# A change to a kernel

A Trainium2 kernel in raw Bass. Each change is traced through the code before it is run; then its result is given, and at the end why.

## The inputs

From the reference program:

~~~python
D_MODEL = 2048
BATCH = 1
SEQ = 512
DEPTH = 1
CHUNK = 64
Q_BLOCK = 128
ROPE_THETA = 10000.0
EPS = 1e-6
MIX_WIDTH = D_MODEL
HEAD_DIM = 128
A_WIDTH = MIX_WIDTH // 2
B_WIDTH = MIX_WIDTH - A_WIDTH
A_HEADS = A_WIDTH // HEAD_DIM
B_HEADS = B_WIDTH // HEAD_DIM
IDX_HEADS = 16
IDX_DIM = 64
TOPK_MAX = 256
SPLITS = (A_WIDTH, A_WIDTH, A_WIDTH, A_WIDTH, IDX_HEADS * IDX_DIM, IDX_DIM, IDX_HEADS,
          B_WIDTH, B_WIDTH, B_WIDTH, B_WIDTH)
N_IN = sum(SPLITS)
DEPTH_2 = 2
SB_HEADS = 8
SB_HEAD_DIM = 128
SB_WIDTH = SB_HEADS * SB_HEAD_DIM
POOL_WINDOWS = (2, 4, 8, 16)
POOL_GROUPS = len(POOL_WINDOWS)
POOL_WIDTH = D_MODEL - SB_WIDTH
POOL_GROUP_DIM = POOL_WIDTH // POOL_GROUPS
MIX_WIDTH_2 = SB_WIDTH + POOL_WIDTH
EVEN_IN = 4 * SB_WIDTH + 2 * POOL_WIDTH
BLOCK_Q = 128
RWKV_HEAD_DIM = 64
RWKV_HEADS = D_MODEL // RWKV_HEAD_DIM
DECAY_LORA = 96
ICLR_LORA = 96
GN_EPS = 64e-5
L2_EPS = 1e-12
LN_EPS = 1e-5
DEEPNORM_ALPHA = (2 * DEPTH_2) ** 0.25
def setup_inputs(seed=0):
    out = dict(first_inputs(seed))
    for name, value in second_inputs(seed + 1).items():
        if name != "x":
            out[name + "_2"] = value
    return out
def setup_inputs(seed=0):
    import zlib
    import numpy as np
    out = dict(_drawn_inputs(seed))
    spreads = {}
    factors = {'ada_b': 4.129,
     'norm_g': 8.0,
     'q_norm_g': 8.0,
     'k_norm_g': 8.0,
     'idx_k_norm_g': 8.0,
     'hgrn_lb_logits': 8.0,
     'hgrn_norm_g': 8.0,
     'ev_pool_scale_2': 4.14,
     'od_w1_2': 8.0,
     'od_w2_2': 8.0,
     'od_a0_2': 8.0,
     'od_k_k_2': 36.091,
     'od_k_a_2': 6.318,
     'od_gn_w_2': 6.85,
     'od_gn_b_2': 25.707}
    for name, (base, spread) in spreads.items():
        noise = np.random.default_rng([zlib.crc32(name.encode()), seed]).standard_normal(out[name].shape)
        drawn = base * np.exp(spread * noise) if base else spread * noise
        out[name] = jnp.asarray(drawn.astype(out[name].dtype))
    for name, factor in factors.items():
        out[name] = (out[name] * factor).astype(out[name].dtype)
    return out
~~~

## The kernel

This version passes the check below. Parts that the changes do not touch are left out, as marked.

~~~python
import math
from contextlib import ExitStack
import numpy as np
import concourse.bass as bass
from concourse import mybir
F32 = mybir.dt.float32
F32R = mybir.dt.float32r
I32 = mybir.dt.int32
ACT = mybir.ActivationFunctionType
ALU = mybir.AluOpType
AX = mybir.AxisListType
P = 128
SEQ = 512
D = 2048
KT = D // P
TB = SEQ // P
LORA = 96
# ... lines 18 to 21 left out
HEADS = 8
HD = 128
IDX_HEADS, IDX_DIM, N_SEL = 16, 64, 128
CH = 64
# ... lines 26 to 28 left out
PAIRS = KT
# ... lines 30 to 46 left out
G_RW = G_LORA + 1
G_OUT3 = G_RW + 16
# ... lines 49 to 76 left out
def done(G):
    return SLOTS * (G + 1) + KEY_SLOTS
KEY_KT = KT // KEY_SLOTS
KEY_AT = SLOTS - 1
def wait(eng, sem, value):
    if not isinstance(value, int) or value > 0:
        eng.wait_ge(sem, value)
def tile(buf, i):
    return buf[:, bass.ds(i * SEQ, SEQ)]
def build(nc, xT, positions, cols_d, mats_d, causal_i_d, rows_d, band_d, wpool_d, lora_d, lora1_d, kw_d, ada_d, gate_d, w_d, out):
    ctx = ExitStack()
    with ctx:
# ... lines 89 to 93 left out
        rkvg_d = nc.dram_tensor("rkvg_scratch", (4, KT, P, SEQ), F32).ap()
        rates_d = nc.dram_tensor("rates_scratch", (KT, 2, P, SEQ), F32).ap()
        facts_d = nc.dram_tensor("factors_scratch", (4, KT, P, SEQ), F32).ap()
        n_d = nc.dram_tensor("blocks_scratch", (2, CH * DIAG), F32).ap()
        y_d = nc.dram_tensor("solved_scratch", (2, CH * DIAG), F32).ap()
        at = (nc.sbuf_base + 31) // 32 * 32
        WS = sb("WS", [P, (2 * KT + 4 * SKT) * SEQ])
# ... lines 101 to 112 left out
        WK = sb("WK", [P, NWK * SEQ])
        TBL = sb("TBL", [P, CAUSAL + 4 * SEQ])
# ... lines 115 to 163 left out
        slot_done = sem("slot_done")
# ... lines 165 to 168 left out
        xl_ready = sem("xl_ready")
# ... lines 170 to 172 left out
        S = {}
        def s(name):
            if name not in S:
                S[name] = sem(name)
            return S[name]
# ... lines 178 to 1161 left out
                nc.vector.tensor_tensor(SP_LO, sp, SP_HI.bitcast(F32), ALU.subtract).then_inc(sk("sp"), 1)
# ... lines 1163 to 1272 left out
        TBL_R = placed("TBL_R", [P, 6 * SEQ], TBL_AT)
        TWA = TBL[0:LORA, 4 * SEQ:6 * SEQ]
        TWA_HI, TWA_LO = TBL_R[0:LORA, 2 * SEQ:4 * SEQ], TBL_R[0:LORA, 4 * SEQ:6 * SEQ]
        LW_IN = lambda w: WK[0:LORA, 4 * SEQ:4 * SEQ + w]
# ... lines 1277 to 1279 left out
        RATE_PAIRS = {0: range(0, 3), 1: range(3, 6), 2: range(6, 8), 4: range(8, 11), 5: range(11, 14), 6: range(14, 16)}
        KEY_PAIRS = {8: range(0, 3), 9: range(3, 6), 10: range(6, 9), 12: range(9, 12), 13: range(12, 14),
# ... lines 1282 to 1284 left out
        RATES_IN, RATES_OUT = 16 * len(RATE_PAIRS), 16 * PAIRS
        U_KEY, U_R, U_A, U_KK, U_SQ, U_HI = range(6)
        IN_KK, IN_HI, IN_NORM, IN_K2, IN_BHI, IN_BONUS = range(6)
        IN_SQ, IN_LO, IN_FACTORS, IN_BLO = range(4)
        def unit(i, u, rounded=False):
            wk_i = 4 + 6 * i + u
            if wk_i < NWK:
                return (WK_R if rounded else WK)[:, wk_i * SEQ:(wk_i + 1) * SEQ]
            return (TBL_R if rounded else TBL)[:, (wk_i - 16) * SEQ:(wk_i - 15) * SEQ]
# ... lines 1294 to 1296 left out
        def key_act_done(n, kind, i):
            return PAIRS + 6 * KEY_PAIRS[n][0] + kind * len(KEY_PAIRS[n]) + i + 1
        def key_dve_done(n, kind, i):
# ... lines 1300 to 1321 stand in the diff
                    at, to = slice(j * w + i * P, j * w + (i + 1) * P), spare(n)[:, 2 * (i % 2) + j, :]
                    th, tl = (a[:, j * SEQ:(j + 1) * SEQ] for a in (TWA_HI, TWA_LO))
# ... lines 1324 to 1326 left out
                m.then_inc(s("prep_products"), 1)
            if k == 3:
                pe.wait_ge(s("prep_act"), pairs[-1] + 1)
        def rate_act(act, n, k):
            pairs = RATE_PAIRS[n]
            np_, w = len(pairs), P * len(pairs)
            if k == 0:
# ... lines 1334 to 1342 stand in the diff
                nc.scalar.activation(wk(12 + 2 * i), spare(n)[:, 2 * (i % 2), :], ACT.Sigmoid, bias=col("w0", q))
                nc.scalar.activation(wk(13 + 2 * i), spare(n)[:, 2 * (i % 2) + 1, :], ACT.Sigmoid, bias=col("a0", q)
# ... lines 1345 to 1354 stand in the diff
        def rate_store(pool, n):
# ... lines 1356 to 1373 stand in the diff
            for i in range(len(KEY_PAIRS[n])):
                pe.wait_ge(s("prep_dve"), key_dve_done(n, IN_LO, i))
                nc.tensor.matmul(spare(n)[:, i, :], ONES64, unit(i, U_HI, True), start=True, stop=False)
                m = nc.tensor.matmul(spare(n)[:, i, :], ONES64, unit(i, U_SQ, True), start=False, stop=True)
            m.then_inc(s("prep_products"), 1)
        def key_bonus_pe(pe, n):
            for i in range(len(KEY_PAIRS[n])):
                pe.wait_ge(s("prep_dve"), key_dve_done(n, IN_BLO, i))
                nc.tensor.matmul(spare(n)[:, i, :], ONES64, unit(i, U_HI, True), start=True, stop=False)
                m = nc.tensor.matmul(spare(n)[:, i, :], ONES64, unit(i, U_KEY, True), start=False, stop=True)
# ... lines 1384 to 1390 stand in the diff
                for i in range(len(pairs)):
                    act.wait_ge(s("prep_dve"), key_dve_done(n, IN_SQ, i))
                    A(unit(i, U_HI, True), unit(i, U_SQ), ACT.Copy).then_inc(s("prep_act"), 1)
            elif k == 2:
                act.wait_ge(s("prep_products"), key_pe_done(n, 0))
# ... lines 1396 to 1398 left out
                for i in range(len(pairs)):
                    A(unit(i, U_HI), unit(i, U_HI), ACT.Exp, scale=-0.5, bias=SC[:, 4:5]).then_inc(s("prep_act"), 1)
                for i, q in enumerate(pairs):
                    A(unit(i, U_SQ), unit(i, U_A), ACT.Identity, scale=col("k_a", q), bias=OMKA[:, q:q + 1]
                      ).then_inc(s("prep_act"), 1)
# ... lines 1404 to 1410 left out
        def key_dve(dve, n, k):
            pairs, V, STT = KEY_PAIRS[n], nc.vector.tensor_tensor, nc.vector.scalar_tensor_tensor
# ... lines 1413 to 1446 left out
        def ws(i, n=1):
            buf, first = ((WS, 0) if i < 48 else (X, 48) if i < 64 else (RAW[0], 64) if i < 68 else (GATE[i - 68], i)
                          if i < 70 else (WK, 54))
            return buf[:, (i - first) * SEQ:(i - first + n) * SEQ]
# ... lines 1451 to 1454 left out
        tok = lambda a, r, m, h: a[rows(r), (2 * m + h) * CH:(2 * m + h + 1) * CH]
# ... lines 1456 to 1461 left out
        each = lambda name: mat(name)[:, 0:CH].unsqueeze(1).to_broadcast([P, 2 * TB, CH]).rearrange(
            "p (b m) n -> p b m n", b=2)
        def kept(q):
            return 10 * ((q + 2) % 3)
        T_VT, T_DT, T_ET, T_KT, T_R1, T_RD, T_RE, T_RR, T_GS, T_BV = range(10)
        T_K, T_N, T_KE, T_Y, T_F, T_P, T_Q, T_X, T_W, T_N5, T_N6, T_GG, T_S, T_REFF = (
            30, 32, 33, 34, 36, 38, 39, 40, 41, 42, 43, 44, 45, 46)
        T_B, T_EN, T_O2, T_SOLVE, T_EB = 52, 53, 57, 60, 63
        T_BP, T_EBP, T_D, T_E = 68, 68, 69, 70
        AKK = lambda q: ws(54 + q % 2)
        LOGW = lambda q: TBL[:, SEQ:2 * SEQ] if q % 2 else ws(62)
# ... lines 1473 to 1480 stand in the diff
        DEC = lambda q: SMALL[:, 80 + 8 * (q % 3):88 + 8 * (q % 3)]
        RSET = TBL[:, 0:SEQ]
        SOLVE_IN = [ws(T_SOLVE)[:, b * 256:(b + 1) * 256].rearrange("p (j i) -> p j i", i=BASE16) for b in range(2)]
        SOLVED = ws(T_SOLVE + 1)[:, 0:P].rearrange("p (c i) -> p c i", i=BASE16)
# ... lines 1485 to 1491 stand in the diff
        def token_done(q, i):
            return 4 * q + (1, 2, 3, 4)[i] if q == 0 else 4 * q + (2, 3, 1, 4)[i]
        def token_copied(q, i):
            return (1, 2, 3, 4)[i] if q == 0 else 5 * q + (1, 3, 0, 4)[i]
        def r1_copied(q):
            return min(5 * q + 7, 5 * PAIRS)
# ... lines 1498 to 1522 stand in the diff
        def by_block(a):
            return a.rearrange("(x y) -> x y", y=DIAG)[:, 0:BASE16 * CH].rearrange("x (j i) -> x j i", i=CH)[
                :, :, 0:BASE16]
        def sp_blocks_out(sp, q):
            sp.wait_ge(wv("nt_sb"), q + 1)
            for r in range(2):
                sp.dma_start(by_row(n_d[q % 2], r), ws(N_OF(q))[rows(r)].rearrange("p (z i) -> p z i", i=CH)
                             ).then_inc(wv("n_out"), 16)
        def sp_blocks_in(sp, q):
            sp.wait_ge(wv("n_out"), 32 * (q + 1))
            for g in range(2):
                sp.dma_start(SOLVE_IN[q % 2][rows(g)], by_block(n_d[q % 2])).then_inc(wv("n_in"), 16)
        def sp_levels(sp, q):
            wait(sp, wv("w"), 2 * q)
            for l, w in ((5, 16), (6, 32)):
# ... lines 1538 to 1544 stand in the diff
                sp.dma_start(by_block(y_d[v % 2])[:, g:BASE16:2, :], SOLVED[rows(g)]).then_inc(wv("y_out"), 16)
        def sp_solved_back(sp, v):
            sp.wait_ge(wv("y_out"), 32 * (v + 1))
            for r in range(2):
                sp.dma_start(YT(v)[rows(r)].rearrange("p (z i) -> p z i", i=CH), by_row(y_d[v % 2], r)
                             ).then_inc(wv("y_in"), 16)
        def at(p, f, first=0):
# ... lines 1552 to 1564 stand in the diff
            nc.gpsimd.tensor_copy(ws(T_SOLVE + 1)[:, 0:P], mat("solve_init"))
            pool.wait_ge(wv("n_in"), 32 * (v + 1))
# ... lines 1567 to 1574 left out
            m.then_inc(wv("solved"), 1)
# ... lines 1576 to 1579 left out
        def pe_token(pe, src, b):
            for m in range(TB):
                i = nc.tensor.transpose(bank(b)[:, m * P:(m + 1) * P], ws(src)[:, m * P:(m + 1) * P], mat("ident"))
            i.then_inc(wv("tok"), 1)
        def pe_token_d(pe, q):
            pe.wait_ge(wv("factors"), 3 * q + 1)
            if q:
                pe.wait_ge(wv("tok_sb"), token_copied(q, 2))
            pe_token(pe, T_D, token_bank(q, 0))
        def pe_token_k(pe, q):
            if q:
                pe.wait_ge(wv("tok_sb"), r1_copied(q - 1))
            pe_token(pe, K_OF(q), 1)
        def pe_token_e(pe, q):
            pe.wait_ge(wv("factors"), 3 * q + 3)
# ... lines 1595 to 1601 stand in the diff
                                     mat("center64"), start=True, stop=True)
            i.then_inc(wv("tok"), 1)
        def pe_pairs(pe, q, lhs, b, done):
            for m in range(TB):
                for r in range(2):
                    for h in range(2):
                        c = 2 * m + r
                        i = nc.tensor.matmul(bank(b + h)[rows(r), m * P:(m + 1) * P], chan(ws(lhs), h, c),
                                             both(RR_OF(q), K_OF(q), rows(h), c * CH), start=True, stop=True)
# ... lines 1611 to 1617 stand in the diff
        def pe_r1(pe, q):
            pe.wait_ge(wv("masked"), 3 * q + 2)
            for m in range(TB):
                for h in range(2):
                    for r in range(2):
                        i = nc.tensor.matmul(tok(bank(1), r, m, h), tok(ws(T_KE), r, m, h),
                                             tok(ws(kept(q) + T_VT), r, m, h), start=True, stop=True)
# ... lines 1625 to 1634 stand in the diff
                        i = nc.tensor.matmul(tok(bank(4), r, m, h), tok(ws(T_N6 if l else T_N5), r, m, h),
                                             tok(ws(T_X), r, m, h), start=True, stop=True)
            i.then_inc(wv("w"), 1)
        def pe_level_y(pe, v, l):
            pe.wait_ge(wv("w_sb"), 2 * v + l + 1)
            for m in range(TB):
                for h in range(2):
                    for r in range(2):
                        i = nc.tensor.matmul(tok(bank(4 if l else 5), r, m, h), tok(ws(T_W), r, m, h),
# ... lines 1644 to 1652 stand in the diff
                    for r in range(2):
                        z = (m % 2) * 2 + h
                        i = nc.tensor.matmul(bank(f)[rows(r), z * P:(z + 1) * P], tok(YT(t), r, m, h),
                                             both(kept(t) + T_KT, kept(t) + T_R1, rows(r), (2 * m + h) * CH),
# ... lines 1657 to 1662 stand in the diff
                    for r in range(2):
                        i = nc.tensor.matmul(bank(6 + r)[rows(h), m * P:(m + 1) * P], tok(ws(T_P), r, m, h),
                                             both(kept(t) + T_DT, kept(t) + T_RD, rows(r), (2 * m + h) * CH),
                                             start=True, stop=True)
            i.then_inc(wv("products"), 1)
        def pe_sums(pe, t, b, first, second, done):
# ... lines 1669 to 1677 left out
            i.then_inc(done, 1)
        def pe_gg(pe, t):
            k = kept(t)
# ... lines 1681 to 1687 stand in the diff
            return ws(T_GG)[:, 0:CH] if c == 1 else ws(T_S)[:, c * CH:(c + 1) * CH]
# ... lines 1689 to 1704 left out
        def first_pe(pe, k):
            if k == 1:
                pe.wait_ge(evac_a, G_OUT3 - 1)
                pe.wait_ge(evac_d, G_OUT3 - 1)
# ... lines 1709 to 1714 left out
        def first_between_pe(pe, n):
            if n == 0:
                pe_token_e(pe, 0)
# ... lines 1718 to 1745 stand in the diff
        def act_decay(act, q):
            act.wait_ge(wv("sums"), 2 * q + 1)
            A(ws(T_EB), ws(T_B), ACT.Exp, scale=-SIG_SUM).then_inc(wv("exps"), 1)
        def act_decay_before(act, q):
            act.wait_ge(wv("sums"), 2 * q + 2)
            A(ws(T_EBP), ws(T_BP), ACT.Exp, scale=-SIG_SUM).then_inc(wv("exps"), 1)
        def act_growth(act, q):
            act.wait_ge(wv("sums"), 2 * q + 1)
            A(ws(T_EN), ws(T_B), ACT.Exp, scale=SIG_SUM).then_inc(wv("exps"), 1)
        def act_chunk_decay(act, q):
# ... lines 1756 to 1762 stand in the diff
            act.wait_ge(wv("tok"), token_done(q, i))
            A(ws(kept(q) + dst), bank(b), ACT.Copy).then_inc(wv("tok_sb"), 1)
        def act_r1(act, q):
            act.wait_ge(wv("r1"), q + 1)
            A(ws(kept(q) + T_R1), bank(1), ACT.Copy, scale=-1.0).then_inc(wv("tok_sb"), 1)
        def act_level(act, v, l):
            act.wait_ge(wv("w"), 2 * v + l + 1)
            A(ws(T_W), bank(4), ACT.Copy).then_inc(wv("w_sb"), 1)
        def act_pq(act, t):
            act.wait_ge(wv("pq"), 2 * t + 2)
# ... lines 1773 to 1777 left out
        def act_oa(act, t):
            act.wait_ge(wv("oa"), t + 1)
            wait(act, wv("done"), t - 1)
            A(by_parity(ws(T_O(t))), banks(2)[:, :, 0:SEQ // 2].rearrange("p b (m n) -> p b m n", n=CH),
              ACT.Copy).then_inc(wv("oa_sb"), 1)
        def act_out_square(act, t):
            act.wait_ge(wv("o"), t + 1)
            A(ws(T_O2), ws(T_O(t)), ACT.Square).then_inc(wv("osq"), 1)
# ... lines 1786 to 1788 left out
        def act_out_exp(act, t):
            act.drain()
            A(ws(T_O2), ws(T_O2), ACT.Exp, scale=-0.5).then_inc(wv("ors"), 1)
        def first_act(act, k):
# ... lines 1793 to 1797 left out
            elif k == 2:
# ... lines 1799 to 1801 left out
                act_token(act, 0, 2)
# ... lines 1803 to 1829 stand in the diff
            dve.drain()
            V(ws(T_BP), ws(T_B), LOGW(q), ALU.subtract).then_inc(wv("sums"), 1)
        def dve_rr(dve, q):
            dve.wait_ge(wv("exps"), exp_done(q, EXP_DECAY))
            V(ws(RR_OF(q)), src(q, T_R), ws(T_EB), ALU.mult)
        def dve_d(dve, q):
            dve.wait_ge(wv("exps"), exp_done(q, EXP_GROWTH))
            if q:
                dve.wait_ge(wv("nt"), q)
                dve.wait_ge(wv("tok"), token_done(q - 1, 0))
# ... lines 1840 to 1848 stand in the diff
            V(by_head(ws(kept(q) + T_RD)), quarter(2, 0), each("incl_each"), ALU.mult).then_inc(wv("masked"), 1)
        def dve_ke(dve, q):
            dve.wait_ge(wv("bt"), q + 1)
            V(by_head(ws(T_KE)), quarter(6, CH), each("strict_each"), ALU.mult).then_inc(wv("masked"), 1)
        def dve_re(dve, q):
            V(by_head(ws(kept(q) + T_RE)), quarter(6, 0), each("incl_each"), ALU.mult).then_inc(wv("masked"), 1)
        def dve_bv(dve, q):
            V(ws(kept(q) + T_BV), BONUS(q), src(q, T_V), ALU.mult).then_inc(wv("bv"), 1)
# ... lines 1857 to 1859 left out
        def dve_level_y(dve, v, l):
            dve.wait_ge(wv("yup"), 2 * v + l + 1)
            m = V(YT(v), YT(v), bank(4 if l else 5), ALU.subtract)
            if l:
                m.then_inc(wv("inverse"), 1)
        def dve_level_x(dve, v):
            dve.drain()
            nc.vector.transpose(ws(T_X), YT(v)).then_inc(wv("inverse"), 1)
# ... lines 1868 to 1881 left out
        def dve_hop(dve, t, c):
            dve.wait_ge(wv("hop"), 7 * t + c)
            STT(state(c + 1), bank(6 + c % 2)[:, 0:CH], DEC(t)[:, c:c + 1], ws(T_GG)[:, c * CH:(c + 1) * CH],
                ALU.mult, ALU.add).then_inc(wv("st"), 1)
        def dve_out(dve, t):
            dve.wait_ge(wv("hop"), 7 * t + 7)
            dve.wait_ge(wv("oa_sb"), t + 1)
            V(ws(T_O(t))[:, CH:], ws(T_O(t))[:, CH:], bank(0)[:, CH:], ALU.add).then_inc(wv("o"), 1)
        def dve_out_scale(dve, t):
            dve.wait_ge(wv("ors"), t + 1)
            STT(ws(T_O(t)), ws(T_O(t)), col("gn_w", t), ws(T_O2), ALU.mult, ALU.mult)
        def dve_out_shift(dve, t):
# ... lines 1894 to 1900 stand in the diff
            if k == 1:
# ... lines 1902 to 1907 left out
            elif k == 2:
                dve.wait_ge(slot_done, done(G_OUT3 - 1) - 1)
# ... lines 1910 to 1912 left out
        def dve_split_part(dve, j):
            wait(dve, wh_ready, slot(G_OUT3, 0) + 1)
            m = nc.vector.tensor_tensor(WL[0][:, j, :], narrow(RAW[0], GC)[:, j, :], WH[0][:, j, :].bitcast(F32), ALU.subtract)
# ... lines 1916 to 1955 stand in the diff
        def _(sp):
# ... lines 1957 to 1995 left out
                w_load(G)
# ... lines 1997 to 2006 stand in the diff
            for k in range(2):
                w_load_g(k)
            sp.wait_ge(s("rk_stored"), 16 * 13)
# ... lines 2010 to 2042 stand in the diff
            for k in range(SLOTS):
                w_load_last(k)
            sp.wait_ge(wv("done"), PAIRS)
# ... lines 2046 to 2120 left out
        def _(pe):
# ... lines 2122 to 2166 left out
            def pe_out_ln(G0, l):
# ... lines 2168 to 2171 left out
                for g in range(1, 4):
                    pe_group(pe, G0 + g, bank=(PJ, AB)[g % 2], ago=1,
                             steps=lambda k: ln_mean_pe(pe, l, g, k),
                             between=(lambda n, m: ln_between_pe(pe, l, n, m)) if g == 3 else None,
                             each=(lambda k, i: ln_each_pe(pe, l, k, i)) if g == 3 else None)
# ... lines 2177 to 2187 left out
            for k in range(SLOTS - 1):
                pe.wait_ge(xl_ready, KT + SKT * (k + 1))
# ... lines 2190 to 2194 left out
            with pe.Fori(1, HEADS) as h:
                pe_group(pe, G_EVA + h, steps=lambda k: sb_pe(pe, h - 1, k),
                         between=lambda n, m: n == 1 and sb_pe(pe, h - 1, "later"))
            pe_group(pe, G_POOL, steps=lambda k: sb_pe(pe, HEADS - 1, k),
                     between=lambda n, m: n == 1 and sb_pe(pe, HEADS - 1, "later"))
            with pe.Fori(1, 4) as g:
                pe_group(pe, G_POOL + g, steps=lambda k: pool_pe(pe, g - 1, k))
# ... lines 2202 to 2216 stand in the diff
            pe.wait_ge(evac_d, G_OUT3)
            for t in range(-3, PAIRS):
# ... lines 2219 to 2221 left out
        def _(act):
# ... lines 2223 to 2329 left out
            for n in range(15):
                beside = n in RATE_PAIRS or n in KEY_PAIRS
                if n == 11:
                    act.wait_ge(s("prep_out"), RATES_OUT + 64 * KEY_PAIRS[12][0])
# ... lines 2334 to 2337 left out
            def last_refill_act(tiles):
                for kt in tiles:
                    act.wait_ge(wv("done"), kt + 1)
# ... lines 2341 to 2353 stand in the diff
            act_split(act, G_OUT3, 1)
# ... lines 2355 to 2357 left out
            act.wait_ge(wv("done"), PAIRS - 1)
# ... lines 2359 to 2366 left out
        def _(dve):
# ... lines 2368 to 2564 left out
            for n in range(15):
                beside = n in RATE_PAIRS or n in KEY_PAIRS
                dve_group(dve, G_RW + n, rw_dve(dve, n, (PJ, AB)[n % 2]) if n < 12 else lambda: None, early=beside,
                          steps=(lambda k: rate_dve(dve, n, k)) if n in RATE_PAIRS else (lambda k: key_dve(dve, n, k))
                          if n in KEY_PAIRS else lambda k: k < SLOTS and mix_dve(dve, 6 + n // 4, k))
# ... lines 2570 to 2580 stand in the diff
                dve_group(dve, G_OUT3 + g, out_dve(dve, 8 + g, 4 * g, 3, (PJ, AB)[g % 2], G_OUT3 + g),
# ... lines 2582 to 2637 left out
    w_in, ev, at = np.asarray(w_in)[0], np.asarray(ev_w_in_2)[0], 0
# ... lines 2639 to 2693 left out
~~~

## The check

Each version is built for the chip and then run in the instruction-level simulator with its race detector on. The run must end, and the outputs must be finite and agree with the reference within bounds. A version can fail by a data race, a semaphore race, a deadlock, NaN or inf, wrong values, a read of memory that it has not written, or a refusal by the build. The simulator fills memory that was never written with NaN and refuses most reads of bytes that still belong to an earlier tile.

## Change 1, to the kernel above

~~~diff
--- before.py
+++ after.py
@@ -1300,22 +1300,22 @@
             return 4 * KEY_PAIRS[n][0] + kind * len(KEY_PAIRS[n]) + i + 1
         def key_pe_done(n, bonus):
             return PAIRS + 2 * list(KEY_PAIRS).index(n) + 1 + bonus
-        def rate_load(sp, n):
+        def rate_load(act, n):
             pairs = RATE_PAIRS[n]
             w = P * len(pairs)
-            sp.wait_ge(xl_ready, KT * (6 + n // 4))
-            wait(sp, s("prep_act"), pairs[0])
-            sp.dma_start(LW_IN(2 * w).rearrange("p (j n) -> p j n", j=2),
+            act.wait_ge(xl_ready, KT * (6 + n // 4))
+            wait(act, s("prep_act"), pairs[0])
+            act.dma_start(LW_IN(2 * w).rearrange("p (j n) -> p j n", j=2),
                          lora_d.rearrange("p (j n) -> p j n", j=2)[:, :, pairs[0] * P:pairs[0] * P + w]
                          ).then_inc(s("prep_in"), 16)
         def rate_pe(pe, n, k):
             pairs = RATE_PAIRS[n]
             np_, w = len(pairs), P * len(pairs)
-            if k == 0:
+            if k == 1:
                 pe.wait_ge(evac_a, G_RW + n)
                 pe.wait_ge(evac_d, G_RW + n)
                 pe.wait_ge(s("rate_parts"), parts_done(n, 1))
-            for i in (range(2) if k == 0 else range(2, np_) if k == 2 else ()):
+            for i in (range(2) if k == 1 else range(2, np_) if k == 2 else ()):
                 if i == 2:
                     pe.wait_ge(s("prep_act"), pairs[0] + 1)
                 for j in range(2):
@@ -1334,9 +1334,11 @@
                 if n == 0:
                     nc.scalar.activation(TWA_HI, TWA, ACT.Copy).then_inc(s("rate_parts"), 1)
                     nc.scalar.activation(ONES64, mat("ones64"), ACT.Copy)
+                rate_load(act, n)
+            if k == 1:
                 act.wait_ge(s("prep_in"), 16 * (list(RATE_PAIRS).index(n) + 1))
                 nc.scalar.activation(LW_HI(2 * w), LW_IN(2 * w), ACT.Copy).then_inc(s("rate_parts"), 1)
-            for i in (range(2) if k == 1 else range(2, np_) if k == 3 else ()):
+            for i in (range(2) if k == 2 else range(2, np_) if k == 3 else ()):
                 q = pairs[i]
                 act.wait_ge(s("prep_products"), q + 1)
                 wait(act, s("prep_out"), 16 * pairs[0])
@@ -1345,10 +1347,10 @@
                                      ).then_inc(s("prep_act"), 1)
         def rate_dve(dve, n, k):
             w = P * len(RATE_PAIRS[n])
-            if k == 0:
-                if n == 0:
-                    dve.wait_ge(s("rate_parts"), 1)
-                    nc.vector.tensor_tensor(TWA_LO, TWA, TWA_HI.bitcast(F32), ALU.subtract).then_inc(s("rate_parts"), 1)
+            if k == 0 and n == 0:
+                dve.wait_ge(s("rate_parts"), 1)
+                nc.vector.tensor_tensor(TWA_LO, TWA, TWA_HI.bitcast(F32), ALU.subtract).then_inc(s("rate_parts"), 1)
+            if k == 1:
                 dve.wait_ge(s("rate_parts"), parts_done(n, 0))
                 nc.vector.tensor_tensor(LW_LO(2 * w), LW_IN(2 * w), LW_HI(2 * w).bitcast(F32), ALU.subtract
                                         ).then_inc(s("rate_parts"), 1)
@@ -1356,18 +1358,18 @@
             for i, q in enumerate(RATE_PAIRS[n]):
                 pool.wait_ge(s("prep_act"), q + 1)
                 pool.dma_start(rates_d[q].rearrange("k p n -> p k n"), blocks4(wk(12 + 2 * i, 2))).then_inc(s("prep_out"), 16)
-        def keys_load(sp, n):
+        def keys_load(act, n):
             pairs = KEY_PAIRS[n]
             if n == 8:
-                sp.wait_ge(s("prep_out"), 16 * PAIRS)
-                sp.wait_ge(s("rk_stored"), 16 * 8)
+                act.wait_ge(s("prep_out"), RATES_OUT)
+                act.wait_ge(s("rk_stored"), 16 * 8)
             if n in (8, 12):
-                sp.wait_ge(xl_ready, KT * (6 + n // 4))
-            wait(sp, s("prep_products"), key_pe_done(n, 0) - 1)
-            wait(sp, s("prep_out"), RATES_OUT + 64 * pairs[0])
-            for i, q in enumerate(pairs):
-                for u, a in ((U_KEY, rkvg_d[1, q]), (U_R, rkvg_d[0, q]), (U_A, rates_d[q, 1])):
-                    sp.dma_start(unit(i, u), a).then_inc(s("prep_in"), 16)
+                act.wait_ge(xl_ready, KT * (6 + n // 4))
+            act.wait_ge(s("prep_products"), key_pe_done(n, 0) - 1)
+            wait(act, s("prep_out"), RATES_OUT + 64 * pairs[0])
+            for u, a in ((U_KEY, rkvg_d[1]), (U_R, rkvg_d[0]), (U_A, rates_d[:, 1])):
+                for i, q in enumerate(pairs):
+                    act.dma_start(unit(i, u), a[q]).then_inc(s("prep_in"), 16)
         def key_squares_pe(pe, n):
             pe.wait_ge(evac_a, G_RW + n)
             pe.wait_ge(evac_d, G_RW + n)
@@ -1384,7 +1386,9 @@
             m.then_inc(s("prep_products"), 1)
         def key_act(act, n, k):
             pairs, A = KEY_PAIRS[n], nc.scalar.activation
-            if k == 1:
+            if k == 0:
+                keys_load(act, n)
+            elif k == 1:
                 act.wait_ge(s("prep_in"), RATES_IN + 48 * (pairs[-1] + 1))
                 for i, q in enumerate(pairs):
                     A(unit(i, U_KK), unit(i, U_KEY), ACT.Identity, bias=ZERO, scale=col("k_k", q)).then_inc(s("prep_act"), 1)
@@ -1473,8 +1477,8 @@
         BONUS = lambda q: ws(71 if q % 2 else 56)
         T_O = lambda t: 58 + (t + 1) % 2
         RR_OF = lambda q: kept(q) + T_RR if q else T_O(1)
-        K_OF = lambda q: T_K if q else T_O(0)
-        N_OF = lambda q: T_N if q else T_O2
+        K_OF = lambda q: T_K + q % 2 if q else T_O(0)
+        N_OF = lambda q: (T_N if q % 2 else T_N + 15) if q else T_O2
         T_IN = lambda q: 48 if q % 2 == 0 else 64
         T_R, T_V, T_KK, T_K2 = range(4)
         YT = lambda v: ws(T_Y + v % 2)
@@ -1485,7 +1489,7 @@
         SCRATCH = ws(T_SOLVE + 1)[:, P:2 * P].rearrange("p (c i) -> p c i", i=BASE16)
         wv = lambda n: s("wv_" + n)
         for name in ("in0", "in1", "chunk", "sums", "exps", "factors", "tok", "tok_sb",
-                     "nt", "nt_sb", "bt", "masked", "r1", "bv", "n_out", "n_in", "levels", "solved", "y_zero", "zeroed",
+                     "nt", "nt_sb", "bt", "masked", "r1", "bv", "n_out", "n_in", "levels", "levels6", "solved", "y_zero", "late0", "late1",
                      "y_out", "y_in", "w", "w_sb", "yup", "inverse", "pq", "pq_sb", "products", "oa", "oa_sb", "fgr",
                      "hop", "st", "o", "osq", "ovar", "ors", "done"):
             wv(name)
@@ -1498,25 +1502,33 @@
         EXP_DECAY, EXP_GROWTH, EXP_BEFORE = range(3)
         def exp_done(q, i):
             return 3 * q + ((1, 2, 3) if q < 2 else (2, 1, 3))[i]
-        def pair_loaded(q):
-            return 112 if q < 2 else 128 * (q // 2) + 96
+        def early_loaded(q):
+            return 64 * (q // 2 + 1)
+        def late_loaded(q):
+            return 48 if q < 2 else 64 * (q // 2) + 32
         def gate_loaded(q):
-            return min(240 + 128 * (q // 2), 1024)
-        def sp_load(sp, q):
+            return min(112 + 64 * (q // 2), 512)
+        def load_early(eng, q):
             if q >= 2:
-                sp.wait_ge(wv(f"in{q % 2}"), gate_loaded(q - 4) if q >= 4 else pair_loaded(q - 2))
-                sp.wait_ge(wv("bv"), q - 1)
-                sp.wait_ge(wv("tok"), token_done(q - 2, 2))
+                eng.wait_ge(wv(f"in{q % 2}"), early_loaded(q - 2))
+                eng.wait_ge(wv("factors"), 3 * (q - 2) + 2)
             for dst, a in ((LOGW(q), rates_d[q, 0]), (AKK(q), facts_d[1, q]), (ws(T_IN(q) + T_R), rkvg_d[0, q]),
-                           (ws(T_IN(q) + T_KK), facts_d[0, q]), (ws(T_IN(q) + T_K2), facts_d[2, q]),
-                           (ws(T_IN(q) + T_V), rkvg_d[2, q]), (BONUS(q), facts_d[3, q])):
-                sp.dma_start(dst, a).then_inc(wv(f"in{q % 2}"), 16)
-        def sp_load_gate(sp, q):
+                           (ws(T_IN(q) + T_KK), facts_d[0, q])):
+                eng.dma_start(dst, a).then_inc(wv(f"in{q % 2}"), 16)
+        def load_late(eng, q):
+            if q >= 2:
+                eng.wait_ge(wv(f"late{q % 2}"), gate_loaded(q - 4) if q >= 4 else late_loaded(q - 2))
+                eng.wait_ge(wv("factors"), 3 * (q - 2) + 3)
+                eng.wait_ge(wv("bv"), q - 1)
+                eng.wait_ge(wv("tok"), token_done(q - 2, 2))
+            for dst, a in ((ws(T_IN(q) + T_K2), facts_d[2, q]), (ws(T_IN(q) + T_V), rkvg_d[2, q]), (BONUS(q), facts_d[3, q])):
+                eng.dma_start(dst, a).then_inc(wv(f"late{q % 2}"), 16)
+        def load_gate(eng, q):
             if q == 4:
-                sp.wait_ge(s("rk_stored"), 256)
-            sp.wait_ge(wv(f"in{q % 2}"), pair_loaded(q + 2) if q + 2 < PAIRS else gate_loaded(q - 2))
-            wait(sp, wv("done"), q - 2)
-            sp.dma_start(ws(kept(q) + T_GS), rkvg_d[3, q]).then_inc(wv(f"in{q % 2}"), 16)
+                eng.wait_ge(s("rk_stored"), 256)
+            eng.wait_ge(wv(f"late{q % 2}"), late_loaded(q + 2) if q + 2 < PAIRS else gate_loaded(q - 2))
+            wait(eng, wv("done"), q - 2)
+            eng.dma_start(ws(kept(q) + T_GS), rkvg_d[3, q]).then_inc(wv(f"late{q % 2}"), 16)
         def by_row(a, r):
             return a.rearrange("(z y) -> z y", y=8 * DIAG)[:, r * 4 * DIAG:r * 4 * DIAG + CH * CH].rearrange(
                 "z (p i) -> p z i", i=CH)
@@ -1538,7 +1550,8 @@
                 for b in range(P // (2 * w)):
                     at, to = b * 2 * w, (b * 2 * w) % CH + w
                     view = lambda i: ws(i)[at:at + w, :].rearrange("p (z i) -> p z i", i=CH)[:, :, to:to + w]
-                    sp.dma_start(view(T_N5 if l == 5 else T_N6), view(N_OF(q))).then_inc(wv("levels"), 16)
+                    sp.dma_start(view(T_N5 if l == 5 else T_N6), view(N_OF(q))
+                                 ).then_inc(wv("levels" if l == 5 else "levels6"), 16)
         def sp_solved_out(sp, v):
             sp.wait_ge(wv("solved"), v + 1)
             for g in range(2):
@@ -1552,13 +1565,11 @@
             if first <= p < PAIRS:
                 f(p)
         def wv_sp(sp, t):
-            at(t + 1, lambda q: sp_solved_out(sp, q), 1)
-            at(t + 2, lambda q: sp_blocks_out(sp, q), 2)
-            at(t + 1, lambda q: sp_solved_back(sp, q), 1)
-            at(t + 2, lambda q: sp_blocks_in(sp, q), 2)
-            at(t + 2, lambda q: sp_levels(sp, q), 2)
-            at(t + 1, lambda q: sp_load_gate(sp, q), 1)
-            at(t + 4, lambda q: sp_load(sp, q), 4)
+            at(t + 3, lambda q: sp_blocks_out(sp, q), 1)
+            at(t + 2, lambda q: sp_solved_out(sp, q), 1)
+            at(t + 3, lambda q: sp_blocks_in(sp, q), 1)
+            at(t + 2, lambda q: sp_solved_back(sp, q), 1)
+            at(t + 2, lambda q: sp_levels(sp, q), 1)
         def pool_solve(pool, v):
             P_TT = nc.gpsimd.tensor_tensor
             wait(pool, wv("y_out"), 32 * v)
@@ -1595,7 +1606,7 @@
             pe.wait_ge(wv("tok_sb"), token_copied(q, 1 if q else 2))
             pe_token(pe, T_E, 1)
         def pe_token_v(pe, q):
-            pe.wait_ge(wv(f"in{q % 2}"), pair_loaded(q))
+            pe.wait_ge(wv(f"late{q % 2}"), late_loaded(q))
             pe.wait_ge(wv("tok_sb"), token_copied(q - 1, 0) if q else token_copied(0, 1))
             for m in range(TB):
                 i = nc.tensor.matmul(bank(token_bank(q, 2))[:, m * P:(m + 1) * P], ws(T_IN(q) + T_V)[:, m * P:(m + 1) * P],
@@ -1611,7 +1622,7 @@
             i.then_inc(done, 1)
         def pe_nt(pe, q):
             pe.wait_ge(wv("factors"), 3 * q + 2)
-            wait(pe, wv("oa_sb"), q - 1)
+            wait(pe, wv("oa_sb"), q - 2)
             pe_pairs(pe, q, T_D, 2, wv("nt"))
         def pe_bt(pe, q):
             pe_pairs(pe, q, T_E, 6, wv("bt"))
@@ -1625,10 +1636,11 @@
             i.then_inc(wv("r1"), 1)
         def pe_level_w(pe, v, l):
             pe.wait_ge(wv("inverse"), 3 * v + l + 1)
-            if not l:
-                pe.wait_ge(wv("levels"), 96 * (v + 1))
-                if v == PAIRS - 1:
-                    pe.wait_ge(wv("ors"), v - 1)
+            if l:
+                pe.wait_ge(wv("levels6"), 32 * (v + 1))
+            else:
+                pe.wait_ge(wv("levels"), 64 * (v + 1))
+                wait(pe, wv("ors"), v - 1)
             for m in range(TB):
                 for h in range(2):
                     for r in range(2):
@@ -1644,9 +1656,8 @@
                                              tok(YT(v), r, m, h), start=True, stop=True)
             i.then_inc(wv("yup"), 1)
         def pe_pq(pe, t, f):
-            if f == 1:
+            if f == 0:
                 pe.wait_ge(wv("inverse"), 3 * t + 3)
-            else:
                 wait(pe, wv("o"), t)
             for m in (2 * f, 2 * f + 1):
                 for h in range(2):
@@ -1657,6 +1668,7 @@
                                              start=True, stop=True)
             i.then_inc(wv("pq"), 1)
         def pe_fg(pe, t):
+            pe.wait_ge(wv("pq_sb"), t + 1)
             pe.wait_ge(wv("masked"), 3 * min(t + 2, PAIRS))
             for m in range(TB):
                 for h in range(2):
@@ -1681,7 +1693,8 @@
             pe_sums(pe, t, 0, (k + T_ET, k + T_VT), (k + T_DT, T_Q), wv("products"))
         def pe_oa(pe, t):
             pe.wait_ge(wv("pq_sb"), t + 1)
-            pe.wait_ge(wv("masked"), 3 * min(t + 1, PAIRS - 1) + 1)
+            pe.wait_ge(wv("masked"), 3 * min(t + 2, PAIRS - 1) + 1)
+            pe.wait_ge(wv("nt_sb"), min(t + 3, PAIRS))
             k = kept(t)
             pe_sums(pe, t, 2, (k + T_VT, k + T_RE), (T_Q, k + T_RD), wv("oa"))
         def state(c):
@@ -1718,28 +1731,28 @@
         def wv_pe(pe, t):
             at(t + 1, lambda p: pe_level_w(pe, p, 0))
             at(t, lambda p: pe_hop(pe, p, 5))
-            at(t + 2, lambda p: pe_token_k(pe, p), 1)
+            at(t + 2, lambda p: pe_token_e(pe, p), 1)
             at(t, lambda p: pe_hop(pe, p, 6))
             at(t + 1, lambda p: pe_level_y(pe, p, 0))
             at(t, lambda p: pe_hop(pe, p, 7))
-            at(t + 2, lambda p: pe_token_e(pe, p), 1)
+            at(t + 3, lambda p: pe_nt(pe, p), 1)
+            at(t + 1, lambda p: pe_level_w(pe, p, 1))
             at(t + 2, lambda p: pe_bt(pe, p))
-            at(t + 1, lambda p: pe_level_w(pe, p, 1))
             at(t + 1, lambda p: pe_level_y(pe, p, 1))
             at(t + 3, lambda p: pe_token_v(pe, p), 1)
-            at(t + 1, lambda p: pe_pq(pe, p, 1))
-            at(t + 1, lambda p: pe_pq(pe, p, 0))
+            for f in range(2):
+                at(t + 1, lambda p: pe_pq(pe, p, f))
             if t < PAIRS - 1:
                 at(t, lambda p: pe_ovar(pe, p))
+            at(t + 1, lambda p: pe_fg(pe, p))
             at(t + 1, lambda p: pe_oa(pe, p))
-            at(t + 1, lambda p: pe_fg(pe, p))
-            at(t + 3, lambda p: pe_nt(pe, p), 1)
             at(t + 1, lambda p: pe_gg(pe, p))
+            at(t + 3, lambda p: pe_token_d(pe, p), 1)
             at(t + 1, lambda p: pe_hop(pe, p, 1))
             at(t + 2, lambda p: pe_r1(pe, p))
             at(t + 1, lambda p: pe_hop(pe, p, 2))
-            at(t + 3, lambda p: pe_token_d(pe, p), 1)
             at(t + 1, lambda p: pe_hop(pe, p, 3))
+            at(t + 3, lambda p: pe_token_k(pe, p), 1)
             at(t + 1, lambda p: pe_hop(pe, p, 4))
         A = nc.scalar.activation
         SIG_SUM = math.exp(-0.5)
@@ -1756,7 +1769,9 @@
             A(DEC(q), ws(T_B)[:, CH - 1:SEQ:CH], ACT.Exp, scale=-SIG_SUM).then_inc(wv("chunk"), 1)
         def act_nt(act, q):
             act.wait_ge(wv("nt"), q + 1)
-            wait(act, wv("levels"), 96 * q)
+            if q > 1:
+                act.wait_ge(wv("levels"), 64 * (q - 1))
+                act.wait_ge(wv("levels6"), 32 * (q - 1))
             A(by_head(ws(N_OF(q))), quarter(2, CH), ACT.Copy).then_inc(wv("nt_sb"), 1)
         def act_token(act, q, i):
             dst, b = (T_DT, T_KT, T_VT, T_ET)[i], token_bank(q, i)
@@ -1803,27 +1818,30 @@
                 act_token(act, 0, 3)
                 act_decay(act, 1)
         def wv_act(act, t):
+            at(t + 1, lambda p: act_level(act, p, 0))
+            at(t + 2, lambda p: act_token(act, p, 3), 1)
+            at(t + 3, lambda p: act_nt(act, p), 1)
+            at(t, lambda p: act_out_square(act, p))
             at(t + 1, lambda p: act_level(act, p, 1))
-            at(t + 2, lambda p: act_chunk_decay(act, p), 1)
-            at(t, lambda p: act_out_square(act, p))
+            at(t + 3, lambda p: act_chunk_decay(act, p), 1)
+            at(t + 5, lambda p: load_early(act, p), 2)
+            at(t + 3, lambda p: act_token(act, p, 2), 1)
             at(t + 1, lambda p: act_pq(act, p))
-            at(t + 3, lambda p: act_growth(act, p), 1)
-            at(t + 3, lambda p: act_decay(act, p), 2)
-            at(t + 3, lambda p: act_decay_before(act, p), 1)
-            at(t + 1, lambda p: act_oa(act, p))
-            at(t + 3, lambda p: act_token(act, p, 2), 1)
-            at(t + 3, lambda p: act_nt(act, p), 1)
+            at(t + 4, lambda p: act_growth(act, p), 1)
+            at(t + 4, lambda p: act_decay(act, p), 2)
+            at(t + 4, lambda p: act_decay_before(act, p), 1)
             at(t, lambda p: act_out_norm(act, p))
             at(t, lambda p: act_out_exp(act, p))
+            at(t + 1, lambda p: act_oa(act, p))
             at(t + 3, lambda p: act_token(act, p, 0), 1)
+            at(t + 4, lambda p: load_late(act, p), 2)
+            at(t + 1, lambda p: load_gate(act, p))
             at(t + 2, lambda p: act_r1(act, p))
-            at(t + 2, lambda p: act_level(act, p, 0))
             at(t + 3, lambda p: act_token(act, p, 1), 1)
-            at(t + 3, lambda p: act_token(act, p, 3), 1)
         V, STT = nc.vector.tensor_tensor, nc.vector.scalar_tensor_tensor
         src = lambda q, m: ws(T_IN(q) + m)
         def dve_sums(dve, q):
-            dve.wait_ge(wv(f"in{q % 2}"), pair_loaded(q))
+            dve.wait_ge(wv(f"in{q % 2}"), early_loaded(q))
             wait(dve, wv("chunk"), q)
             nc.vector.tensor_tensor_scan(ws(T_B), RSET, LOGW(q), 0.0, ALU.mult, ALU.add).then_inc(wv("sums"), 1)
         def dve_sums_before(dve, q):
@@ -1840,9 +1858,11 @@
             V(ws(T_D), AKK(q), ws(T_EN), ALU.mult).then_inc(wv("factors"), 1)
         def dve_k(dve, q):
             dve.wait_ge(wv("exps"), exp_done(q, EXP_BEFORE))
-            wait(dve, wv("bt"), q)
+            wait(dve, wv("bt"), q - 1)
             V(ws(K_OF(q)), src(q, T_KK), ws(T_EBP), ALU.mult).then_inc(wv("factors"), 1)
         def dve_e(dve, q):
+            dve.wait_ge(wv(f"late{q % 2}"), late_loaded(q))
+            wait(dve, wv("bt"), q)
             V(ws(T_E), src(q, T_K2), ws(T_EN), ALU.mult).then_inc(wv("factors"), 1)
         def dve_rd(dve, q):
             dve.wait_ge(wv("nt_sb"), q + 1)
@@ -1894,7 +1914,7 @@
             dve.drain()
             STT(ws(T_O(t)), ws(T_O(t)), col("gn_b", t), ws(kept(t) + T_BV), ALU.add, ALU.add)
         def dve_result(dve, t):
-            dve.wait_ge(wv(f"in{t % 2}"), gate_loaded(t))
+            dve.wait_ge(wv(f"late{t % 2}"), gate_loaded(t))
             dve.drain()
             V(tile(WK, t), ws(T_O(t)), ws(kept(t) + T_GS), ALU.mult).then_inc(wv("done"), 1)
         def first_dve(dve, k):
@@ -1916,40 +1936,36 @@
             if j == SKT - 1:
                 m.then_inc(wl_ready, 1)
         def wv_dve(dve, t):
-            at(t + 3, lambda p: dve_sums(dve, p), 2)
-            at(t + 3, lambda p: dve_sums_before(dve, p), 2)
-            at(t + 3, lambda p: dve_d(dve, p), 1)
-            at(t + 3, lambda p: dve_rr(dve, p), 1)
-            at(t + 3, lambda p: dve_k(dve, p), 1)
+            at(t, lambda p: dve_hop(dve, p, 5))
+            at(t - 1, lambda p: dve_out_scale(dve, p))
+            at(t, lambda p: dve_hop(dve, p, 6))
+            at(t + 1, lambda p: dve_level_y(dve, p, 0))
+            at(t + 1, lambda p: dve_level_x(dve, p))
+            at(t, lambda p: dve_out(dve, p))
+            at(t - 1, lambda p: dve_out_shift(dve, p))
+            at(t - 1, lambda p: dve_result(dve, p))
+            at(t + 2, lambda p: dve_ke(dve, p))
+            at(t + 1, lambda p: dve_level_y(dve, p, 1))
+            at(t + 3, lambda p: dve_e(dve, p), 1)
+            at(t + 4, lambda p: dve_sums(dve, p), 2)
+            at(t + 2, lambda p: dve_re(dve, p))
+            at(t + 4, lambda p: dve_sums_before(dve, p), 2)
+            at(t + 3, lambda p: dve_rd(dve, p), 1)
+            at(t + 2, lambda p: dve_bv(dve, p))
             at(t + 1, lambda p: dve_factors(dve, p))
             at(t + 1, lambda p: dve_gg(dve, p))
-            at(t + 3, lambda p: dve_rd(dve, p), 1)
             at(t + 1, lambda p: dve_hop(dve, p, 1))
+            at(t + 4, lambda p: dve_d(dve, p), 1)
             if t == PAIRS - 2:
                 dve_split_part(dve, 0)
             at(t + 1, lambda p: dve_hop(dve, p, 2))
+            at(t + 4, lambda p: dve_rr(dve, p), 1)
             if t == PAIRS - 2:
                 dve_split_part(dve, 1)
-            at(t + 3, lambda p: dve_e(dve, p), 1)
             at(t + 1, lambda p: dve_hop(dve, p, 3))
-            at(t, lambda p: dve_out_scale(dve, p))
             at(t + 2, lambda p: dve_inverse(dve, p))
             at(t + 1, lambda p: dve_hop(dve, p, 4))
-            if t == PAIRS - 2:
-                dve_split_part(dve, 2)
-            at(t + 1, lambda p: dve_hop(dve, p, 5))
-            at(t, lambda p: dve_out_shift(dve, p))
-            if t == PAIRS - 2:
-                dve_split_part(dve, 3)
-            at(t + 1, lambda p: dve_hop(dve, p, 6))
-            at(t + 2, lambda p: dve_level_y(dve, p, 0))
-            at(t + 2, lambda p: dve_level_x(dve, p))
-            at(t + 1, lambda p: dve_out(dve, p))
-            at(t + 3, lambda p: dve_ke(dve, p))
-            at(t + 3, lambda p: dve_re(dve, p))
-            at(t, lambda p: dve_result(dve, p))
-            at(t + 2, lambda p: dve_level_y(dve, p, 1))
-            at(t + 3, lambda p: dve_bv(dve, p))
+            at(t + 4, lambda p: dve_k(dve, p), 1)
         s("reset_in")
         s("out_stored")
         @block.sync
@@ -1997,10 +2013,6 @@
             w_load_lora(G_LORA)
             for n in range(15):
                 w_load(G_RW + n, G_QI + 1)
-                if n in RATE_PAIRS:
-                    rate_load(sp, n)
-                elif n in KEY_PAIRS:
-                    keys_load(sp, n)
             def w_load_g(k):
                 sp.wait_ge(wl_ready, slot(G_OUT3 - 1, k) - 1)
                 sp.dma_start(RAW[k % 2][:, :], w_d[G_OUT3 - G_QI - 2, k]).then_inc(raw_in[k % 2], 16)
@@ -2010,33 +2022,30 @@
             sp.wait_ge(s("res_stored"), 128)
             sp.wait_ge(slot_done, done(G_RW + 12))
             sp.wait_ge(s("prep_out"), RATES_OUT + 64 * KEY_PAIRS[14][0])
-            sp_load(sp, 0)
+            load_early(sp, 0)
+            load_late(sp, 0)
             for k in range(2, SLOTS):
                 w_load_g(k)
             sp.wait_ge(wl_ready, done(G_OUT3 - 1) - 1)
             sp.wait_ge(s("prep_out"), RATES_OUT + 64 * PAIRS)
-            sp_load(sp, 1)
+            load_early(sp, 1)
+            load_late(sp, 1)
             sp_blocks_out(sp, 0)
             sp_blocks_in(sp, 0)
             sp.wait_ge(wv("y_zero"), 1)
             for v in range(2):
                 for r in range(2):
                     sp.dma_start(by_row(y_d[v], r), YT(0)[rows(r)].rearrange("p (z i) -> p z i", i=CH)
-                                 ).then_inc(wv("zeroed"), 16)
+                                 ).then_inc(s("prep_in"), 16)
             sp_levels(sp, 0)
-            sp.wait_ge(wv("zeroed"), 64)
+            sp.wait_ge(s("prep_in"), RATES_IN + 48 * PAIRS + 64)
             sp_solved_out(sp, 0)
             sp_solved_back(sp, 0)
-            sp_load(sp, 2)
-            sp_blocks_out(sp, 1)
-            sp_blocks_in(sp, 1)
-            sp_levels(sp, 1)
-            sp_load(sp, 3)
-            sp.wait_ge(slot_done, done(G_OUT3 - 1))
-            sp_load_gate(sp, 0)
-            for t in range(0, PAIRS):
+            for t in range(-2, PAIRS):
                 wv_sp(sp, t)
+            sp.wait_ge(wv("factors"), 3 * PAIRS)
             sp.wait_ge(wv("bv"), PAIRS)
+            sp.wait_ge(wv("tok"), token_done(PAIRS - 1, 2))
             def w_load_last(k):
                 wait(sp, wl_ready, slot(G_OUT3, k) - 1)
                 sp.dma_start(RAW[k % 2][:, :], w_d[G_OUT3 - G_QI - 1, k]).then_inc(raw_in[k % 2], 16)
@@ -2202,15 +2211,17 @@
             pe_out_ln(G_OUT2, 0)
             pe_group(pe, G_LORA, refill=4, bank=AB, ago=1, width=LORA)
             def key_pe(n, k):
-                if k == 1:
+                if k == 3:
+                    pe.wait_ge(s("prep_act"), key_act_done(n, IN_BONUS, len(KEY_PAIRS[n]) - 1))
+            def keys_each_pe(n, k, i):
+                if k == 2 and i == 2:
                     key_squares_pe(pe, n)
-                elif k == 3:
-                    pe.wait_ge(s("prep_act"), key_act_done(n, IN_BONUS, len(KEY_PAIRS[n]) - 1))
             for n in range(15):
                 pe_group(pe, G_RW + n, refill=5 + n // 4 if n % 4 == 0 else None, bank=(PJ, AB)[n % 2], ago=1,
                          steps=(lambda k: rate_pe(pe, n, k)) if n in RATE_PAIRS else (lambda k: key_pe(n, k))
                          if n in KEY_PAIRS else None,
-                         between=(lambda row, m: row == 2 and key_bonus_pe(pe, n)) if n in KEY_PAIRS else None)
+                         between=(lambda row, m: row == 2 and key_bonus_pe(pe, n)) if n in KEY_PAIRS else None,
+                         each=(lambda k, i: keys_each_pe(n, k, i)) if n in KEY_PAIRS else None)
             pe_group(pe, G_RW + 15, bank=AB, ago=1, steps=lambda k: first_pe(pe, k),
                      between=lambda row, m: first_between_pe(pe, row))
             pe.wait_ge(evac_a, G_OUT3)
@@ -2341,13 +2352,15 @@
                     nc.scalar.activation(tile(XH, kt), wk(kt), ACT.Copy).then_inc(xh_ready, 1)
             for t in range(-4, PAIRS - 2):
                 wv_act(act, t)
+            act_level(act, PAIRS - 1, 0)
+            act_out_square(act, PAIRS - 2)
             act_level(act, PAIRS - 1, 1)
-            act_out_square(act, PAIRS - 2)
+            load_gate(act, PAIRS - 1)
             act_pq(act, PAIRS - 1)
             act_split(act, G_OUT3, 0)
-            act_oa(act, PAIRS - 1)
             act_out_norm(act, PAIRS - 2)
             act_out_exp(act, PAIRS - 2)
+            act_oa(act, PAIRS - 1)
             act.wait_ge(wv("done"), PAIRS - 2)
             last_refill_act(range(8))
             act_out_square(act, PAIRS - 1)
@@ -2570,11 +2583,21 @@
             dve_group(dve, G_RW + 15, lambda: None, last=True, steps=lambda k: first_dve(dve, k))
             for t in range(-3, PAIRS - 1):
                 wv_dve(dve, t)
+            dve_hop(dve, PAIRS - 1, 5)
+            dve_split_part(dve, 2)
+            dve_hop(dve, PAIRS - 1, 6)
+            dve_split_part(dve, 3)
+            dve_out_scale(dve, PAIRS - 2)
+            dve_out(dve, PAIRS - 1)
+            dve_out_shift(dve, PAIRS - 2)
+            dve_result(dve, PAIRS - 2)
             dve.drain()
             dve_refill(dve, 9, lambda kt: wk(kt), range(4))
             dve_split(dve, G_OUT3, 1)
             nc.vector.memset(SUM, 0.0)
-            wv_dve(dve, PAIRS - 1)
+            dve_out_scale(dve, PAIRS - 1)
+            dve_out_shift(dve, PAIRS - 1)
+            dve_result(dve, PAIRS - 1)
             dve.drain()
             dve_refill(dve, 9, lambda kt: wk(kt), range(4, KT))
             for g in range(3):
~~~

### Trace

1. The diff, hunk by hunk.
 - `rate_load` goes from SP to ACT, and rate steps move from k 0 to 1 (`prep_in`, `rate_parts`).
 - `keys_load` goes to ACT, in u-major order; `key_squares_pe` moves to k 2, i 2.
 - `K_OF` becomes 30/31 and `N_OF` becomes 32/47.
 - `in0/in1` split into early loads and `late0/late1`; `levels6` splits from `levels`; `zeroed` becomes `prep_in`.
 - SP order becomes blocks_out(t+3), solved_out(t+2), blocks_in(t+3), solved_back(t+2), levels(t+2). Loads and gates go to ACT.
 - `pe_nt` moves before `pe_pq`, with `oa_sb` q-2; waits of pq, fg, oa, level_w and act_nt change.
 - PE, ACT and DVE orders and the ACT and DVE tails are rewritten.

2. Rate loads. `wait(act, s("prep_act"), pairs[0])` guards LW_IN: the previous group's sigmoids followed PE products, which followed the ACT and DVE splits. The ACT read at k 1 waits `prep_in` 16 per group. PE's first two pairs and ACT's first two sigmoids sit at k 1 and k 2, with the last at k 2 and k 3, so the order closes.

3. Key loads. Is the moved queue safe against the previous group's PE reads? `key_pe_done(n, 0) - 1` is the previous bonus: for n=8 it is 16, for n=9 it is 18. Stores out are covered by `RATES_OUT + 64 * pairs[0]`. ACT consumes after `RATES_IN + 48 * (pairs[-1] + 1)`. The later zeroing target is 96 + 768 + 64 on the same semaphore, matching four further DMAs.

4. New tiles. WS has 2·16 + 4·4 = 48 tiles if SKT is 4, so 31 and 47 lie inside it; the printed names T_K=30, T_N=32, T_REFF=46 and T_IN=48 do not name them. dve_k(q) waits `bt` q-1, hence bt(q-2), which follows nt and token_k of that pair. act_nt(q) waits 64(q-1) and 32(q-1), which are all level DMAs through q-2; SP's earlier n_out wait comes before them.

5. Load counts. Early is 64 per pair. On late0: late(0)=48, late(2)=96, gate(0)=112, late(4)=160, gate(2)=176. These match `late_loaded` and `gate_loaded`; the final gate is 8·64=512. load_late(4) at ACT t=0 waits gate(0) of t=-1. Reads are released by factors (T_K2), bv (T_V, BONUS) and tok (T_V). Early tiles are released by k(q-2), which follows sums, d and rr on DVE.

6. Deadlock, steady trip t. DVE sums(t+4) needs chunk(t+3), which ACT runs after out_square(t), which needs only out(t), earlier on DVE. rd(t+3) needs nt(t+3), earlier on PE than bt(t+2). PE fg(t+1) needs pq_sb(t+1) and re(t+2); both precede any use of its result. load_late(t+4) needs bv(t+2), reached without that load. SP's blocks_out(t+3) needs nt(t+3), which needs nothing from SP later than solved_back(t+1) and levels(t+1) of the previous trip. The printed lines show no cycle.

7. Exponent tiles. Growth overwrites T_EN in place: does e(q-1) still read it? DVE runs e(t+3) before sums(t+4), and growth(t+4) waits that sum. DEC has three slots: chunk_decay(t+3) overwrites slot t, but out_square(t) before it waits `o`, after hop6(t).

8. PSUM. nt(t+3) in banks 2 and 3 waits `oa_sb` t+1, the copy of oa(t). oa(t+1) then waits rd(t+3) and nt_sb t+4, both readers of those banks. In bank 1, token_e(t+2) is copied before act_level(t+1,1), whose result leads to inverse and pq; r1 comes after fg's pq_sb wait. bank 0 is held by pq's `o` wait. token_bank's definition is left out.

9. solved_back(v) is a DMA into the tile of pair v-2, whose readers include PE level_y and pq and whose writers include DVE level_y(v-2,1). The DMA itself waits only `y_out` 32(v+1). What orders it after pq(v-2)?
 - Before the change, nt(v) followed pq(v-2) in the same PE trip, so nt_sb → n_out → n_in → solved → y_out carried the order.
 - After it, PE trip v-3 runs nt(v), level_w(v-2,1), level_y(v-2,1), pq(v-2). That chain now starts before the readers.

10. Middle trip, v=7, SP t=5. SP first runs blocks_out(8), waiting nt_sb 9. nt(8) is in PE trip 5, after pq(5) of trip 4. PE completes matmuls in program order, and pq(5) waited `inverse` for DVE's write. So solved_back(7) is ordered, by the next pair's blocks_out. The first steady trips have it too: v=2 is preceded by blocks_out(3).

11. Last trip, v=15, SP t=13. `at(t + 3, ...)` gives p=16, which fails `first <= p < PAIRS`, so no blocks_out runs. SP then has:
 - blocks_out(15) at t=12: nt_sb 16, from nt(15) in PE trip 12.
 - levels(14) at t=12: `w` 28, from level_w(13,1), PE trip 12.
 - solved_out(15): solved 16; solved_back(15): y_out 512.
 Pool's printed waits are y_out 480 and n_in 512, both from that same nt(15); lines 1567 to 1574 are left out.
 After nt(15) and level_w(13,1), PE trip 12 still has level_y(13,1), which reads `tok(YT(v)...)`, and pq(13), which reads `tok(YT(t)...)`. DVE still updates YT(13) by `V(YT(v), YT(v), bank(4 if l else 5), ALU.subtract)`. YT(13) and YT(15) are both ws(35).

12. Could levels(15) close it? It waits `w` 30, from level_w(14,1) in PE trip 13, which is after pq(13); but wv_sp issues it after solved_back(15). No inverse, yup or pq wait appears on SP. Pool's solve may take long enough in practice, yet elapsed time is not an order; the Trainium skill's overview says engines synchronize only through semaphores. The write to ws(35) therefore stands unordered with PE's reads and DVE's write.

13. Tail. ACT takes level(15,0), square(14), level(15,1), gate(15), pq(15), split, norm(14), exp(14), oa(15). oa(15) needs done 14, given by result(13) in DVE trip 14. DVE's out(15) then needs oa_sb 16. No circular wait appears, and RAW[0] is reloaded after factors 48, bv 16 and tok.

14. Weighing. Counts and slots balance, and no cycle appears. One ordering is lost: moving nt ahead of pq leaves the final pair's solved_back unordered with pair 13's YT accesses. The forecast is a data race in SBUF at the last pair, reported by the race detector; hidden Pool lines are the only place that could still close it.

Verdict before the run: it fails with a data race (chance of passing: 20 in 100).

### Result

The version failed with a data race.

~~~text
RaceCondition: Single-core race (core 0)
WRITE(WS) without proper synchronization with prior op READ(WS) which is PE instruction #15377, but this WRITE is only synchronized with PE instructions through #15340. The current op is SDMA packets on HWDGE queue of SP (qSPDynamicHW) engines 0,1,2,3,4,5,6,7,8,9,10,11,12,13,14,15 (#496 on engine 0).
Prior Instruction I-14147 :  PE Matmult wait:S[wv_o]>=13 out=[dt.float32@PJ_set:[[2048, 64], [1, 128]]] in=[dt.float32@WS_set+1536:[[24576, 64], [512, 2], [1, 64]], dt.float32@WS_set+17920:[[24576, 64], [1, 64]]] start_tensor_calc=True stop_tensor_calc=True tile_size=(64, 64) tile_position=(0, 0) 
Current Instruction I-629 :  SP DMACopy wait:S[wv_y_out]>=512 out=[dt.float32@WS_set+17920:[[24576, 64], [64, 8], [1, 64]]] in=[dt.float32@solved_scratch_set+66560:[[64, 64], [8320, 8], [1, 64]]] queue=qSPDynamicHW mode=Copy oob_is_err=True cce_op=AluOpType.bypass single_packet=False ant_dge_precooked=False  update:S[wv_y_in]+=16
~~~

## Trying a fix

Step 11 found it: `dt.float32@WS_set+17920` is tile 35, `YT(15)`; `S[wv_y_out]>=512` is `sp_solved_back(sp, 15)`, `S[wv_o]>=13` is `pe_pq(pe, 13, 0)`. A repair must hold that DMA until both halves of `pq(13)` finish; `pq` counts them.

~~~diff
--- before.py
+++ after.py
@@ -1559,4 +1559,5 @@
         def sp_solved_back(sp, v):
             sp.wait_ge(wv("y_out"), 32 * (v + 1))
+            wait(sp, wv("pq"), 2 * (v - 1))
             for r in range(2):
                 sp.dma_start(YT(v)[rows(r)].rearrange("p (z i) -> p z i", i=CH), by_row(y_d[v % 2], r)
~~~

For v=15 the wait is 28, reached by `pq(13)`, which itself waited `inverse` 42, so the DVE update is ordered too. For v=2 to 14 `blocks_out(v + 1)` already implies it. `pq(v - 2)` needs only `solved_back` and `levels` of pair v-2, both issued in earlier SP trips, so no cycle follows. Later increments come in PE order. The main risk is a second fault in the rewritten tail, hidden because the run stopped at pair 15. Chance of passing: 80 in 100.

The patched version passed the check.

The pass confirms that pair 15's write into ws(35) now follows both halves of `pq(13)` and that the wait closes no cycle; no second fault showed in the tail. The patched version was not run on a chip. The patch cures the fault. For pairs 2 to 14 the wait adds no order. It gives up only the overlap of the last `solved_back` with pair 13's reads.

## Why change 1 failed

The deciding rule is from the Trainium skill's overview: engines run in parallel and synchronize only through semaphores. Before the change, nt(15) followed pq(13) in one PE trip, so `nt_sb` and the chain up to `y_out` carried the order. The change issues nt(15) ahead of pq(13), and the last SP trip has no `blocks_out(16)` to wait for a later `nt`. A chip has the same hazard; whether its timing would expose it was not tested.

The trace in hindsight. The forecast before the run was right, and step 11 decided it. Recounted: the counts hold, but two labels are loose. In step 3 the 16 for n=8 counts the rate products, because no bonus precedes the first key group. In step 11 `y_out` 480 is completed by solved_out(14), whose own chain starts at nt(14); it follows nt(15) because SP issues it after blocks_out(15). Neither changes the verdict.

Steps 11 and 14 left the hidden Pool lines open. The message settles that: the DMA is synchronized with PE only through #15340, short of the reader. Step 10's cover for earlier pairs is consistent with the printed order.

Step 12's unordered DVE write is not named by the message, but it follows from the printed lines: that write comes before `inverse` 42, which `pe_pq` of pair 13 waits, so the patched version covers it too. Step 4's tile total rested on an assumed SKT; the message's partition step of 24576 elements for WS, 48 tiles of 512, confirms it. Also, step 8 left token_bank unresolved because it is not printed.

To carry over. When an instruction moves earlier in one engine's queue, list every tile reuse that relied on its old place as an implied completion signal. Check the last trip separately, where a guarded call that supplied the order for earlier trips may be skipped.
